# A change to a kernel

A Trainium2 kernel in raw Bass. Each change is traced through the code before it is run; then its result is given, and at the end why.

## The inputs

From the reference program:

~~~python
D_MODEL = 1024
BATCH = 1
SEQ = 256
DEPTH = 2
LRU_WIDTH = 512
LRU_BLOCKS = 8
LRU_BLOCK = LRU_WIDTH // LRU_BLOCKS
LRU_C = 8.0
CONV_WIDTH = 4
RWKV_HEADS = 8
RWKV_HEAD = 64
RWKV_WIDTH = RWKV_HEADS * RWKV_HEAD
W_LORA = 64
A_LORA = 64
G_LORA = 128
LN_X_EPS = 1e-5 * RWKV_HEAD
MLSTM_HEADS = 8
MLSTM_HEAD = 128
MLSTM_WIDTH = MLSTM_HEADS * MLSTM_HEAD
MLSTM_CHUNK = 128
D_FF = 2816
N_EXPERTS = 8
TOP_K = 2
EXPERT_BLOCK = 256
RMS_EPS = 1e-6
EVEN_IN = 2 * LRU_WIDTH + 3 * RWKV_WIDTH + W_LORA + A_LORA + G_LORA
ODD_IN = 2 * MLSTM_WIDTH + 2 * MLSTM_HEADS
kernel_name = 'hybrid_rglru_rwkv7_mlstm_moe'
~~~

The reference program's inputs, by name, type and shape:

~~~text
x: float32 [1, 256, 1024]
l0_norm_mix: float32 [1024]
l0_w_in: float32 [1024, 2816]
l0_conv_w: float32 [4, 512]
l0_conv_b: float32 [512]
l0_gate_a_w: float32 [8, 64, 64]
l0_gate_a_b: float32 [512]
l0_gate_x_w: float32 [8, 64, 64]
l0_gate_x_b: float32 [512]
l0_lru_lambda: float32 [512]
l0_shift_mu: float32 [1792]
l0_w0: float32 [512]
l0_w_up: float32 [64, 512]
l0_a0: float32 [512]
l0_a_up: float32 [64, 512]
l0_g_up: float32 [128, 512]
l0_k_k: float32 [512]
l0_k_a: float32 [512]
l0_r_k: float32 [8, 64]
l0_ln_x_w: float32 [512]
l0_ln_x_b: float32 [512]
l0_w_out: float32 [1024, 1024]
l0_norm_ffn: float32 [1024]
l0_ffn_w1: float32 [1024, 2816]
l0_ffn_w3: float32 [1024, 2816]
l0_ffn_w2: float32 [2816, 1024]
l1_norm_mix: float32 [1024]
l1_w_in: float32 [1024, 2064]
l1_conv_w: float32 [4, 1024]
l1_conv_b: float32 [1024]
l1_wq: float32 [8, 128, 128]
l1_wk: float32 [8, 128, 128]
l1_wv: float32 [8, 128, 128]
l1_ig_b: float32 [8]
l1_fg_b: float32 [8]
l1_mh_norm_w: float32 [1024]
l1_w_out: float32 [1024, 1024]
l1_norm_ffn: float32 [1024]
l1_router: float32 [1024, 8]
l1_moe_w1: float32 [8, 1024, 2816]
l1_moe_w3: float32 [8, 1024, 2816]
l1_moe_w2: float32 [8, 2816, 1024]
final_norm: float32 [1024]
~~~

## The kernel

This version passes the check below. Parts that the changes do not touch are left out, as marked.

~~~python
from contextlib import ExitStack
import numpy as np
import concourse.bass as bass
from concourse import mybir
ALU = mybir.AluOpType
ACT = mybir.ActivationFunctionType
AX = mybir.AxisListType
F32 = mybir.dt.float32
I32 = mybir.dt.int32
U32 = mybir.dt.uint32
U8 = mybir.dt.uint8
P = 128
T = 256
D = 1024
KD = D // P
CH = T // P
F = 2816
NF = F // P
RS = NF // 2
GROUPS = [(0, 4), (4, 8), (8, 11)]
E = 8
HD = 64
L = 64
NC = T // L
LV = 6
DECAY = float(np.exp(-0.5))
SLOTS = 96
PASSES = -(-T // SLOTS)
HALF = F // 2
QN = HALF // 4
NB = QN // 32
STAGES = 2 * E
UNITS = STAGES * KD
TILES = STAGES * NB
USLOTS = 9
DSLOTS = 7
GATHERS = ((0, 2), (2, 5), (5, 8))
VECS = {}
NV = 0
# ... lines 40 to 46 left out
EPS, MEAN_D, ONES, BLK, IDENT, MEAN_H, BLKM, SU, IU, IOTA, ROWS = [2 * (i > 0) + P * (i - (i > 0)) for i in range(11)]
MASKS, LOW, EYE = ROWS + P, ROWS + 2 * P, ROWS + 2 * P + (LV - 1) * L
NCONST = EYE + L
# ... lines 50 to 77 left out
def hybrid_rglru_rwkv7_mlstm_moe(nc, A, out):
    ctx = ExitStack()
    with ctx:
        def sb(name, shape, dt=F32):
            return ctx.enter_context(nc.sbuf_tensor(name, shape, dt))
        def sem(name):
            return ctx.enter_context(nc.semaphore(name))
        REG = RS * D
        W = sb("W", [P, 3 * REG])
        RA, RB, RC = 0, REG, 2 * REG
        x = sb("x", [P, KD, T])
        xn = sb("xn", [P, KD, T])
        SN = 12900
        S = sb("S", [P, SN])
# ... lines 92 to 95 left out
        rs = sb("rs", [P, T])
        ps = ctx.enter_context(nc.psum_tensor("ps", [P, 8, 512], F32))
        def view(buf, start, pattern, /, **dims):
            n = 1
            for v in dims.values():
                n *= v
            return buf[:, start:start + n].rearrange(pattern, **dims)
        def col(name, j):
            return vec[:, VECS[name] + j:VECS[name] + j + 1]
        def con(at, rows=slice(0, P), n=P):
            return cf[rows, at:at + n]
        WIN_BLOCKS = [(20, 2), (12, 4), (8, 4), (0, 4), (16, 4), (4, 4)]
# ... lines 108 to 119 left out
        def take(n):
            nonlocal at
            at += n
            assert at <= SN
            return at - n
# ... lines 125 to 127 left out
        AR = view(S, take(2048), "p (j c a t) -> p j c a t", j=4, c=NC, a=2, t=L)
# ... lines 129 to 141 left out
        KB = RA + 2048
# ... lines 143 to 147 left out
        XX = view(W, RA, "p (q x j t) -> p q x j t", q=4, x=2, j=4, t=L)
        NR = view(W, KB, "p (q j a t) -> p q j a t", q=4, j=4, a=2, t=L)
        RBt = view(W, KB + 2048, "p (q j t) -> p q j t", q=4, j=4, t=L)
        M = view(W, KB + 3072, "p (q j t) -> p q j t", q=4, j=4, t=L)
        Z = view(W, KB + 4096, "p (q j t) -> p q j t", q=4, j=4, t=L)
        ML = view(W, KB + 5120, "p (l q j t) -> p l q j t", l=LV - 1, q=4, j=4, t=L)
        RHS = view(W, KB + 5120, "p (c u j v) -> p c u j v", c=CH, u=2, j=4, v=HD)
# ... lines 155 to 157 left out
        ST = view(W, KB + 11264, "p (c j v) -> p c j v", c=NC - 1, j=4, v=HD)
        XB = KB + 12288
# ... lines 160 to 162 left out
        U = view(W, XB + 6144, "p (c u j v) -> p c u j v", c=CH, u=2, j=4, v=HD)
# ... lines 164 to 166 left out
        OMM = misc[:, 48:62]
        OKA = misc[:, 62:66]
        DSC = misc[:, 66:82].rearrange("p (j c) -> p j c", j=4)
        w1r = view(W, RA, "p (k n) -> p k n", k=KD, n=RS * P)
        w3r = view(W, RB, "p (k n) -> p k n", k=KD, n=RS * P)
        w2r = view(W, RC, "p (s n) -> p s n", s=RS, n=D)
        sil0 = view(S, 0, "p (b t) -> p b t", b=4, t=T)
        hid0 = view(S, 1024, "p (b t) -> p b t", b=4, t=T)
        wxm = view(W, RA, "p (k n) -> p k n", k=KD, n=D)
        wgt = view(W, RA + KD * D, "p (k n) -> p k n", k=KD, n=16)
        sel = W[0:8, RA + KD * D + 128:RA + KD * D + 128 + 8 * P].rearrange("p (h n) -> p h n", h=8)
        wz = view(W, RB, "p (k n) -> p k n", k=KD, n=D)
        wo1 = view(W, RC, "p (k n) -> p k n", k=KD, n=D)
        wqkv = view(W, RC + KD * D, "p (a h n) -> p a h n", a=3, h=8, n=P)
        q1 = view(W, RA, "p (h t) -> p h t", h=8, t=T)
# ... lines 182 to 192 left out
        CN = view(S, take(512), "p (b t) -> p b t", b=2, t=T)
# ... lines 194 to 208 left out
        SG = view(S, take(E * T), "p (e t) -> p e t", e=E, t=T)
        OH = view(S, take(CH * E * SLOTS), "p (c e s) -> p c e s", c=CH, e=E, s=SLOTS)
        xtok = xn[:, :, :].rearrange("p (c k) t -> p c (k t)", c=CH)
        UN = 2 * 4 * QN
# ... lines 213 to 228 left out
        in_w1, in_w3, in_w2 = in_u[0:3], in_u[3:6], in_u[6:9]
        U_BASE, D_BASE = 2, 1
# ... lines 231 to 233 left out
        sq_done, mean_done, root_done, xn_done = sem("sq_done"), sem("mean_done"), sem("root_done"), sem("xn_done")
# ... lines 235 to 238 left out
        z_done, sg_done, am_done, a_done, g_done, g_out, cum_done, e_done = [sem(n) for n in
            ("z_done", "sg_done", "am_done", "a_done", "g_done", "g_out", "cum_done", "e_done")]
        lam_exp, sp4_done, lgelu = sem("lam_exp"), sem("sp4_done"), sem("lgelu")
        conv0, lgate, lgate_out, lth, lroot, y_lru = [sem(n) for n in
            ("conv0", "lgate", "lgate_out", "lth", "lroot", "y_lru")]
        ops_done, tr_done, tr_out, pair_done, pair_out, xt_init, m_raw, low_done, scaled = [sem(n) for n in
            ("ops_done", "tr_done", "tr_out", "pair_done", "pair_out", "xt_init", "m_raw", "low_done", "scaled")]
        zmm, zcp, xmm, xcp = sem("zmm"), sem("zcp"), sem("xmm"), sem("xcp")
        nv_done, nv_out, u_done, u_out, st_done, st_out, y_done, y_out = [sem(n) for n in
            ("nv_done", "nv_out", "u_done", "u_out", "st_done", "st_out", "y_done", "y_out")]
        ln_mm, ln_c, ln_sq, ln_root, bonus_mm, y_rw = [sem(n) for n in
            ("ln_mm", "ln_c", "ln_sq", "ln_root", "bonus_mm", "y_rw")]
        wo_done, res_done = sem("wo_done"), sem("res_done")
        up_done, silu_done, hid_done, down_done = [sem(n) for n in ("up_done", "silu_done", "hid_done", "down_done")]
        gt_done, p1, rows_in, row_g, row_m, rows_done, gtr_done, gtok_out = [sem(n) for n in
            ("gt_done", "p1", "rows_in", "row_g", "row_m", "rows_done", "gtr_done", "gtok_out")]
        xm_out, z_out, conv1, xc_done, qkv_done, qk_out, kv_out = [sem(n) for n in
            ("xm_out", "z_out", "conv1", "xc_done", "qkv_done", "qk_out", "kv_out")]
        bc_done, kq_done, dlog_done, exp_done, masked, wts_done, enm_out, qsc_done, kw_done = [sem(n) for n in
            ("bc_done", "kq_done", "dlog_done", "exp_done", "masked", "wts_done", "enm_out", "qsc_done", "kw_done")]
        cn_done, cn_out, sT_done, nd_done, h_done, hsq_done, hm_done, hroot_done, y1_done = [sem(n) for n in
            ("cn_done", "cn_out", "sT_done", "nd_done", "h_done", "hsq_done", "hm_done", "hroot_done", "y1_done")]
        lg_done, tk_done, tk_out, rt_exp_in, rt_exp, sel_done, pos_done, pos_out, slots_done, flag_done = [sem(n) for n in
            ("lg_done", "tk_done", "tk_out", "rt_exp_in", "rt_exp", "sel_done", "pos_done", "pos_out", "slots_done", "flag_done")]
        oh_done, ohg_done, sgt_done, sg_out = [sem(n) for n in ("oh_done", "ohg_done", "sgt_done", "sg_out")]
        m_u, m_silu, m_hid, m_ht, m_d, m_yout, m_sc, m_add, m_gather, m_xg = [sem(n) for n in
            ("m_u", "m_silu", "m_hid", "m_ht", "m_d", "m_yout", "m_sc", "m_add", "m_gather", "m_xg")]
        x_final, pos_shifted = sem("x_final"), sem("pos_shifted")
        SQ = {"mix0": 0, "ffn0": 1, "mix1": 2, "ffn1": 3, "final": 4}
        block = ctx.enter_context(nc.Block())
        TURNS = [("project", i) for i in range(10)] + [("gate", i) for i in range(4)] + [("project", 10)]
        PAIRS = []
# ... lines 271 to 273 left out
        SHIFTED = (0, 1, 2, 3, 4, 7, 8)
        MIXAT = {8 + i: i for i in range(4)} | {12 + i: 4 + i for i in range(4)} | {16 + i: 8 + i for i in range(4)} | {20: 12, 21: 13}
        def half(i):
            return slice(HD * i, HD * i + HD)
        @block.sync
        def _(sp):
# ... lines 280 to 287 left out
            def ring(w1, w3, w2, h, wait13, wait2):
                for g, (s0, s1) in enumerate(GROUPS):
                    c0, c1 = (RS * h + s0) * P, (RS * h + s1) * P
                    wait13(g)
                    sp.dma_start(w1r[:, :, s0 * P:s1 * P], w1[:, :, c0:c1]).then_inc(in_w1[g], 16)
                    sp.dma_start(w3r[:, :, s0 * P:s1 * P], w3[:, :, c0:c1]).then_inc(in_w3[g], 16)
                    wait2(g)
                    sp.dma_start(w2r[:, s0:s1, :], w2[:, RS * h + s0:RS * h + s1, :]).then_inc(in_w2[g], 16)
# ... lines 296 to 300 left out
            for g, (s0, s1) in enumerate(GROUPS):
                sp.dma_start(w1r[:, :, s0 * P:s1 * P], f1[:, :, s0 * P:s1 * P]).then_inc(in_w1[g], 16)
                sp.dma_start(w3r[:, :, s0 * P:s1 * P], f3[:, :, s0 * P:s1 * P]).then_inc(in_w3[g], 16)
            sp.wait_ge(wo_done, 4)
            for g, (s0, s1) in enumerate(GROUPS):
                sp.dma_start(w2r[:, s0:s1, :], f2[:, s0:s1, :]).then_inc(in_w2[g], 16)
            ring(f1, f3, f2, 1, lambda g: sp.wait_ge(up_done, GROUPS[g][1]),
                 lambda g: sp.wait_ge(down_done, GROUPS[g][1]))
            w = A["l1_w_in"].rearrange("(k p) n -> p k n", p=P)
            sp.wait_ge(up_done, NF)
            sp.dma_start(wgt, A["wgt"].rearrange("p (k n) -> p k n", k=KD)).then_inc(in_xm, 16)
            sp.dma_start(sel, A["sel"].rearrange("p (h n) -> p h n", h=8)).then_inc(in_xm, 16)
            sp.dma_start(wxm, w[:, :, 0:D]).then_inc(in_xm, 16)
            sp.dma_start(wz, w[:, :, D:2 * D]).then_inc(in_z, 16)
            sp.wait_ge(down_done, NF)
            sp.dma_start(wqkv, A["wqkv"].rearrange("p (a h n) -> p a h n", a=3, h=8)).then_inc(in_qkv, 16)
            sp.dma_start(wo1, A["l1_w_out"].rearrange("(k p) n -> p k n", p=P)).then_inc(in_wo1, 16)
            u13 = A["moe13"].rearrange("(u p) n -> u p n", p=P)
            u2 = A["moe2"].rearrange("(u p) n -> u p n", p=P)
            def load_u(n, u):
                sp.dma_start(w13[(UNITS * n + u) % USLOTS], u13[u].rearrange("p (w q n) -> p w q n", w=2, q=4)).then_inc(in_u[(UNITS * n + u) % USLOTS], 16)
            def load_d(n, v):
                sp.dma_start(w2t[(TILES * n + v) % DSLOTS], u2[v]).then_inc(in_d[(TILES * n + v) % DSLOTS], 16)
            def refill_up(n, g):
                for k in range(KD):
                    u = g * KD + k
                    if u + USLOTS < UNITS:
                        sp.wait_ge(m_u, UNITS * n + u + 1)
                        load_u(n, u + USLOTS)
            def refill_down(n, pair):
                for v in (2 * pair + DSLOTS, 2 * pair + 1 + DSLOTS):
                    if v < TILES:
                        sp.wait_ge(m_d, NB * E * n + pair + 1)
                        load_d(n, v)
            def refills(n):
                refill_up(n, 0)
                for e in range(E):
                    refill_up(n, 2 * e + 1)
                    for p in range(5):
                        refill_down(n, NB * e + p)
                    if e < E - 1:
                        refill_up(n, 2 * e + 2)
                    for p in range(5, NB):
                        refill_down(n, NB * e + p)
# ... lines 345 to 351 left out
            load_u(0, 0)
            sp.wait_ge(wo_done, 8)
            load_u(0, 8)
            sp.dma_start(wrt, A["wrt"].rearrange("p (k e) -> p k e", k=KD)).then_inc(in_rt, 16)
# ... lines 356 to 369 left out
            for k in range(KD):
                sp.wait_ge(xn_done, 4 * KD + k + 1)
                sp.dma_start(out[k * P:(k + 1) * P, :], xn[:, k, :]).then_inc(stored, 16)
            sp.wait_ge(stored, 16 * KD)
        @block.gpsimd
        def _(pool):
            n = [0]
            def step(ins):
                n[0] += 1
                ins.then_inc(pool_seq, 1)
                pool.wait_ge(pool_seq, n[0])
            nc.gpsimd.memset(lxp[:, :, 0:3], 0.0).then_inc(zeroed, 1)
            pool.wait_ge(in_con, 32)
            pool.wait_ge(proj, 1)
            nc.gpsimd.tensor_copy(XX[:, :, :, :, :].rearrange("p q x j t -> p (q x j) t"),
                                  con(EYE, n=L).unsqueeze(1).broadcast_to([P, 32, L])).then_inc(xt_init, 1)
            pool.wait_ge(e_done, 2)
            pool.wait_ge(ops_done, 1)
            for src, dst in ((Bm, Bs), (Kt, Ks)):
                nc.gpsimd.tensor_tensor(dst.rearrange("p j (c t) -> p (j c) t", c=NC), src[:, :, :].rearrange("p j (c t) -> p (j c) t", c=NC),
                                        DSC.rearrange("p j c -> p (j c)").unsqueeze(2).broadcast_to([P, 4 * NC, L]), ALU.mult).then_inc(scaled, 1)
            pool.wait_ge(m_raw, 2)
            for lv in range(2, LV):
                nc.gpsimd.tensor_tensor(ML[:, lv - 1].rearrange("p q j t -> p (q j) t"), M[:, :, :, :].rearrange("p q j t -> p (q j) t"),
                                        con(LOW + (lv - 1) * L, n=L).unsqueeze(1).broadcast_to([P, 16, L]), ALU.mult).then_inc(low_done, 1)
            pool.wait_ge(res_done, 16)
            nc.gpsimd.memset(xmp[:, :, 0:3], 0.0).then_inc(zeroed, 1)
            for h in range(8):
                pool.wait_ge(exp_done, h + 1)
                b = h % 2
                nc.gpsimd.tensor_tensor(dmat[:, b, :].rearrange("p (c t) -> p c t", c=CH), dmat[:, b, :].rearrange("p (c t) -> p c t", c=CH),
                                        con(IU).unsqueeze(1).broadcast_to([P, CH, P]), ALU.mult).then_inc(masked, 1)
        @block.tensor
        def _(pe):
            def mm(o, l, r, start, stop, **kw):
                return nc.tensor.matmul(o, l, r, start=start, stop=stop, **kw)
            def norm_mean(i, bank):
                for k in range(KD):
                    pe.wait_ge(sq_done, KD * i + k + 1)
                    ins = mm(ps[:, bank, 0:T], con(MEAN_D), xn[:, k, :], k == 0, k == KD - 1)
                ins.then_inc(mean_done, 1)
            pe.wait_ge(in_con, 32)
            norm_mean(0, 4)
            def drained(turn):
                kind, i = TURNS[turn]
                if kind == "gate":
                    pe.wait_ge(lgate_out, i + 1)
                elif i in SHIFTED:
                    pe.wait_ge(mixed, 2 * SHIFTED.index(i) + 2)
                else:
                    pe.wait_ge(lgact, 2 * (5, 6, 9, 10).index(i) + 2)
            def project(turn):
# ... lines 422 to 434 left out
            def lru_gate(turn):
                i = TURNS[turn][1]
                drained(turn - 4)
                for u in range(2):
                    j = 2 * (i % 2) + u
                    ins = mm(ps[:, turn % 4, u * T:(u + 1) * T], (gate_a, gate_x)[i // 2][:, j, :], xc0[:, j, :], True, True)
                ins.then_inc(lgate, 1)
# ... lines 442 to 459 left out
            def transposed(i, src):
                for c in range(CH):
                    for j in range(4):
                        ins = nc.tensor.transpose(ps[:, 4 + (2 * i + c) % 4, j * P:(j + 1) * P], src[:, j, c * P:(c + 1) * P], con(IDENT))
                    ins.then_inc(tr_done, 1)
# ... lines 465 to 473 left out
            pe.wait_ge(kk_sq, 1)
            pe.wait_ge(root_done, 1)
            for i in range(2):
                ins = mm(ps[:, 4 + i, :], con(BLK), tmp[:, 2 * i:2 * i + 2, :].rearrange("p j t -> p (j t)"), True, True)
# ... lines 478 to 539 left out
            def cols(c2, j):
                return slice(c2 * T + j * L, c2 * T + (j + 1) * L)
            def values_in(c2):
                for j in range(4):
                    for u in range(2):
                        for par in range(2):
                            ins = mm(ps[half(u), par, cols(c2, j)], NR[half(u), 2 * c2 + par, j, 0, :], Vt[half(u), c2, j, half(par)],
                                     c2 == 0 and j == 0, c2 == 0 and u == 0, skip_group_check=True)
                return ins
            def values_state(c):
                c2, u = divmod(c, 2)
                for j in range(4):
                    for par in range(2):
                        mm(ps[half(par), 4 + u, cols(c2, j)], Ktk[half(u), c2, j, half(par)], Vt[half(u), c2, j, half(par)],
                           c2 == 0 and j == 0, False, skip_group_check=True)
            def values_out(u):
                for c2 in range(CH):
                    for j in range(4):
                        for par in range(2):
                            mm(ps[half(par), 6 + u, cols(c2, j)], Vt[half(u), c2, j, half(par)], NR[half(u), 2 * c2 + par, j, 1, :],
                               c2 == 0 and j == 0, False, skip_group_check=True)
# ... lines 561 to 598 left out
            def project_out(w, ds, ks):
                for d in ds:
                    for k in ks:
                        ins = mm(ps[:, d // 2, (d % 2) * T:(d % 2 + 1) * T], w[:, k, d * P:(d + 1) * P],
                                 xn[:, k, :], k == 0 and d % 2 == 0, k == KD - 1, skip_group_check=True)
                    if d % 2 and ks[-1] == KD - 1:
                        ins.then_inc(wo_done, 1)
            pe.wait_ge(in_wo0, 16)
            pe.wait_ge(y_out, 2)
# ... lines 608 to 617 left out
                ins = mm(ps[:, 4 + i, :], con(BLKM), y0f[:, 2 * i:2 * i + 2, :].rearrange("p j t -> p (j t)"), True, True)
            ins.then_inc(ln_mm, 1)
            project_out(wo0, range(2, KD), range(4))
            for i in range(2):
                pe.wait_ge(y_rw, i + 1)
                project_out(wo0, range(KD), range(4 + 2 * i, 6 + 2 * i))
            norm_mean(1, 4)
            pe.wait_ge(root_done, 2)
            def up(f):
                h, s = divmod(f, RS)
                g = min(s // 4, 2)
                if s % 4 == 0:
                    pe.wait_ge(in_w1[g], 16 * (h + 1))
                    pe.wait_ge(in_w3[g], 16 * (h + 1))
                if f >= 4:
                    pe.wait_ge(hid_done, f - 3)
                for a, w in enumerate((w1r, w3r)):
                    for k in range(KD):
                        if f == 0 and a == 0:
                            pe.wait_ge(xn_done, KD + k + 1)
                        ins = mm(ps[:, 4 + f % 4, a * T:(a + 1) * T], w[:, k, s * P:(s + 1) * P], xn[:, k, :],
                                 k == 0, k == KD - 1)
                ins.then_inc(up_done, 1)
            def down(f):
                h, s = divmod(f, RS)
                if s % 4 == 0:
                    pe.wait_ge(in_w2[min(s // 4, 2)], 16 * (h + 1))
                pe.wait_ge(hid_done, f + 1)
                for d in range(KD):
                    ins = mm(ps[:, d // 2, (d % 2) * T:(d % 2 + 1) * T], w2r[:, s, d * P:(d + 1) * P], hid0[:, f % 4, :],
                             f == 0 and d % 2 == 0, f == NF - 1, skip_group_check=True)
                ins.then_inc(down_done, 1)
            up(0)
            up(1)
            pe.wait_ge(res_done, 8)
            for f in range(NF):
                if f + 2 < NF:
                    up(f + 2)
                down(f)
            norm_mean(2, 4)
            pe.wait_ge(in_xm, 48)
            for a in range(2):
                for k in range(KD):
                    if a == 0:
                        pe.wait_ge(xn_done, 2 * KD + k + 1)
                    ins = mm(ps[0:8, 5, a * T:(a + 1) * T], wgt[:, k, 8 * a:8 * a + 8], xn[:, k, :], k == 0, k == KD - 1)
            ins.then_inc(gt_done, 1)
            pe.wait_ge(res_done, 16)
            for i in range(8):
                w, c0 = (wxm, 2 * i * P) if i < 4 else (wz, (2 * i - 8) * P)
# ... lines 668 to 699 left out
            def spread(h):
                b0 = 4 * (h % 2)
                if h >= 2:
                    pe.wait_ge(enm_out, h - 1)
                    pe.wait_ge(qsc_done, h - 1)
                    pe.wait_ge(cn_out, h - 1)
                    pe.wait_ge(sT_done, h - 1)
                mm(ps[:, b0, :], sel[:, h, :], row[:, 2:4, :].rearrange("p n t -> p (n t)"), True, True)
                mm(ps[:, b0 + 1, 0:P], sel[:, h, :], row[:, 4, 0:P], True, True).then_inc(bc_done, 1)
                for c in range(CH):
                    ins = mm(ps[:, b0 + 2, c * P:(c + 1) * P], k1[:, h, c * P:(c + 1) * P], q1[:, h, c * P:(c + 1) * P], True, True)
                ins.then_inc(kq_done, 1)
# ... lines 712 to 761 left out
            def gather(n, i):
                e0, e1 = GATHERS[i]
                pe.wait_ge(oh_done, 2 * n + (1 if i == 0 else 2))
                o, w = (e1 - e0) * SLOTS, KD * n * len(GATHERS)
                for k in range(KD):
# ... lines 767 to 781 left out
            def scatter_matrices(n):
                pe.wait_ge(ohg_done, n + 1)
                for i in range(4):
                    if i >= 2:
                        pe.wait_ge(sg_out, 4 * n + i - 1)
                    for u in range(2):
                        for c in range(CH):
                            ins = nc.tensor.transpose(ps[:, 6 + i % 2, u * T + c * P:u * T + (c + 1) * P], OHg[:, 2 * i + u, c, :], con(IDENT))
                    ins.then_inc(sgt_done, 1)
            def scatter(n, e, r):
                if r == 0:
                    pe.wait_ge(m_yout, E * n + e + 1)
                if e == E - 1:
                    pe.wait_ge(m_add, 2 * (E * n + e))
                pe.wait_ge(m_hid, 3 * (STAGES * n + min(2 * e + 3, STAGES - 1)) + 1 + r)
                for d in range(4):
                    ins = mm(ps[:, 2 * r + d // 2, (d % 2) * T:(d % 2 + 1) * T], ye[:, (4 * r + d) * P:(4 * r + d + 1) * P],
                             SG[:, e, :], True, True)
                ins.then_inc(m_sc, 1)
            def up(n, g):
                e = g // 2
                if n or g:
                    pe.wait_ge(m_hid, 3 * (STAGES * n + g))
                if g >= 4 and g % 2 == 0:
                    pe.wait_ge(m_add, 2 * (E * n + e - 1))
                if g in (0, 4, 10):
                    pe.wait_ge(m_xg, 20 * n + {0: 4, 4: 12, 10: 20}[g])
                for k in range(KD):
                    u = UNITS * n + g * KD + k
                    pe.wait_ge(in_u[u % USLOTS], 16 * (U_BASE + u // USLOTS + 1))
                    for t in range(3):
                        for w in range(2):
                            for q in range(4):
                                ins = mm(ps[32 * q:32 * q + 32, 2 * t + w, 0:QN], xg[:, e, k, 32 * t:32 * t + 32],
                                         w13[u % USLOTS][:, w, q, :], k == 0, k == KD - 1)
                    ins.then_inc(m_u, 1)
# ... lines 818 to 836 left out
            def experts(n):
                gather(n, 0)
                up(n, 0)
                scatter_matrices(n)
                gather(n, 1)
                up(n, 1)
                gather(n, 2)
                pe.wait_ge(m_xg, 20 * n + 20)
                for p in range(5):
                    down(n, 0, p)
                for e in range(E):
                    if e < E - 1:
                        up(n, 2 * e + 2)
                    for p in range(5, NB):
                        down(n, e, p)
                    if e < E - 1:
                        up(n, 2 * e + 3)
                        for p in range(5):
                            down(n, e + 1, p)
                            if p in (1, 2):
                                scatter(n, e, p - 1)
                for r in range(2):
                    scatter(n, E - 1, r)
# ... lines 860 to 863 left out
            with pe.If(over != 0):
                for n in range(1, PASSES):
                    pe.wait_ge(m_add, 2 * E * n)
                    experts(n)
            norm_mean(4, 4)
        @block.scalar
        def _(act):
            n = [0]
            def step(ins):
                n[0] += 1
                ins.then_inc(act_seq, 1)
                act.wait_ge(act_seq, n[0])
            A_ = nc.scalar.activation
            act.dma_start(vec[:, :], A["vecs"]).then_inc(in_con, 16)
            act.dma_start(lm[:, :], A["lm"]).then_inc(in_late, 16)
            act.dma_start(gb[:, :], A["gb"]).then_inc(in_late, 16)
            def norm_squares(ready, each):
                for k in range(KD):
                    ready(k)
                    A_(xn[:, k, :], x[:, k, :], ACT.Square).then_inc(sq_done, 1)
            def norm_root(i, bank):
                A_(misc[:, 86:87], con(EPS, n=1), ACT.Sqrt)
                act.wait_ge(mean_done, i + 1)
                if i:
                    act.wait_ge(xn_done, KD * i)
                A_(rs[:, :], ps[:, bank, 0:T], ACT.Sqrt, bias=con(EPS, n=1)).then_inc(root_done, 1)
            act.wait_ge(in_x, 16)
            norm_squares(lambda k: None, None)
            act.wait_ge(in_con, 32)
            norm_root(0, 4)
            step(A_(SPM, vec[:, VECS["l0_lru_lambda"]:VECS["l0_lru_lambda"] + 4], ACT.Abs))
            A_(SPM, SPM, ACT.Exp, scale=-1.0).then_inc(lam_exp, 1)
            def shifted(i):
                act.wait_ge(proj, i + 1)
                act.wait_ge(omm_done, 1)
                for u in range(2):
                    m = MIXAT[PAIRS[i][2] + u]
                    A_(mix[:, m, :], ps[:, i % 4, u * T:(u + 1) * T], ACT.Copy, scale=OMM[:, m:m + 1]).then_inc(part, 1)
# ... lines 902 to 911 left out
            act.wait_ge(kk_ready, 1)
            A_(tmp[:, :, :], kk[:, :, :], ACT.Square).then_inc(kk_sq, 1)
            shifted(3)
            act.wait_ge(kk_sum, 1)
# ... lines 916 to 934 left out
            def m_copy(c2):
                act.wait_ge(pair_out, 3 * c2 + 3)
                for par in range(2):
                    ins = A_(M[:, 2 * c2 + par].rearrange("p j t -> p (j t)"), ps[:, 4 + 2 * c2 + par, 0:T], ACT.Copy)
                ins.then_inc(m_raw, 1)
# ... lines 940 to 977 left out
                A_(y0[:, :, :, u, :], ps[:, 6 + u, :].rearrange("p (c j t) -> p j c t", c=CH, j=4), ACT.Copy).then_inc(y_out, 1)
            act.wait_ge(ln_c, 1)
            A_(y0f[:, :, :], y1f[:, :, :], ACT.Square).then_inc(ln_sq, 1)
            act.wait_ge(ln_mm, 2)
            A_(y0f[:, :, :].rearrange("p j t -> p (j t)"), ps[:, 4:6, :].rearrange("p b n -> p (b n)"), ACT.Sqrt,
               bias=con(EPS + 1, n=1)).then_inc(ln_root, 1)
            act.wait_ge(wo_done, 4)
            norm_squares(lambda k: act.wait_ge(res_done, k + 1), None)
            norm_root(1, 4)
            for f in range(NF):
                act.wait_ge(up_done, f + 1)
                if f >= 4:
                    act.wait_ge(hid_done, f - 3)
                A_(sil0[:, f % 4, :], ps[:, 4 + f % 4, 0:T], ACT.Silu).then_inc(silu_done, 1)
            norm_squares(lambda k: act.wait_ge(res_done, 8 + k + 1), None)
            norm_root(2, 4)
            act.wait_ge(gt_done, 1)
            act.wait_ge(in_late, 32)
            A_(row[:, 0, :], ps[0:8, 5, 0:T], ACT.Identity, bias=gb[:, 0:1])
            A_(row[:, 1, :], ps[0:8, 5, T:2 * T], ACT.Identity, bias=gb[:, 1:2])
            step(A_(row[:, 2, :], ps[0:8, 5, T:2 * T], ACT.Abs, bias=gb[:, 1:2]))
# ... lines 999 to 1002 left out
            for j in range(8):
                act.wait_ge(conv1, j + 1)
                A_(xc1[:, j, :], xc1[:, j, :], ACT.Silu, bias=col("l1_conv_b", j)).then_inc(xc_done, 1)
            for i in range(4):
                act.wait_ge(p1, i + 5)
# ... lines 1008 to 1030 left out
            for i in range(4):
                act.wait_ge(h_done, 2 * i + 2)
                A_(xc1[:, 2 * i:2 * i + 2, :], h1[:, 2 * i:2 * i + 2, :], ACT.Square).then_inc(hsq_done, 1)
            A_(misc[:, 86:87], con(EPS, n=1), ACT.Sqrt)
            act.wait_ge(h_done, 8)
            for i in range(4):
                act.wait_ge(hm_done, i + 1)
                A_(q1[:, 2 * i:2 * i + 2, :], ps[:, i, :].rearrange("p (u t) -> p u t", u=2), ACT.Sqrt, bias=con(EPS, n=1)).then_inc(hroot_done, 1)
            act.wait_ge(wo_done, 8)
            norm_squares(lambda k: act.wait_ge(res_done, 16 + k + 1), None)
            norm_root(3, 4)
            act.wait_ge(tk_done, 4)
            for u in range(4):
                A_(xtok[:, u // 2, (u % 2) * 512:(u % 2 + 1) * 512], ps[:, u, :], ACT.Copy).then_inc(tk_out, 1)
            act.wait_ge(rt_exp_in, 1)
            A_(rt[:, 6, 0:2], rt[:, 6, 0:2], ACT.Exp).then_inc(rt_exp, 1)
            def gathered(n, i):
                e0, e1 = GATHERS[i]
                if i == 0:
                    for b in range(4):
                        act.wait_ge(m_gather, 20 * n + b + 1)
                        A_(xg[:, e0:e1, 2 * b:2 * b + 2, :].rearrange("p e k s -> p k e s"),
                           ps[:, b, 0:2 * (e1 - e0) * SLOTS].rearrange("p (k e s) -> p k e s", k=2, e=e1 - e0), ACT.Copy).then_inc(m_xg, 1)
                else:
                    for k in range(KD):
                        act.wait_ge(m_gather, 20 * n + 4 + 8 * (i - 1) + k + 1)
                        A_(xg[:, e0:e1, k, :], ps[:, 6 + k % 2, 0:(e1 - e0) * SLOTS].rearrange("p (e s) -> p e s", e=e1 - e0), ACT.Copy).then_inc(m_xg, 1)
            def scatter_matrices(n):
                for i in range(4):
                    act.wait_ge(sgt_done, 4 * n + i + 1)
                    A_(SG[:, 2 * i:2 * i + 2, :].rearrange("p e t -> p (e t)"), ps[:, 6 + i % 2, :], ACT.Copy).then_inc(sg_out, 1)
            def gate(n, g):
                act.wait_ge(m_u, KD * (STAGES * n + g + 1))
                for t in range(3):
                    i = 3 * (STAGES * n + g) + t
                    if i >= 2:
                        act.wait_ge(m_hid, i - 1)
                    A_(sil[:, i % 2, :], ps[:, 2 * t, 0:QN], ACT.Silu).then_inc(m_silu, 1)
            def expert_out(n, e):
                act.wait_ge(m_d, NB * (E * n + e + 1))
                if n or e:
                    act.wait_ge(m_sc, 2 * (E * n + e))
                for i in range(2):
                    for b2 in range(2):
                        ins = A_(ye[64 * b2:64 * b2 + 64, 512 * i:512 * (i + 1)], ps[64 * i:64 * i + 64, 6 + b2, :], ACT.Copy)
                ins.then_inc(m_yout, 1)
            def experts(n):
                gathered(n, 0)
                gate(n, 0)
                scatter_matrices(n)
                gathered(n, 1)
                gate(n, 1)
                gathered(n, 2)
                for e in range(E):
                    if e < E - 1:
                        gate(n, 2 * e + 2)
                    expert_out(n, e)
                    if e < E - 1:
                        gate(n, 2 * e + 3)
            experts(0)
            act.wait_ge(flag_done, 1)
            over = act.value_load(flag[0:1, 0:1], min_val=0, max_val=1)
            with act.If(over != 0):
                for turn in range(1, PASSES):
                    experts(turn)
            act.wait_ge(x_final, 1)
            norm_squares(lambda k: None, None)
            norm_root(4, 4)
        @block.vector
        def _(dve):
            V = nc.vector
            n = {}
            def step(ins, s=dve_seq):
                n[s.name] = n.get(s.name, 0) + 1
                ins.then_inc(s, 1)
                dve.wait_ge(s, n[s.name])
            def log1p_exp(y, s, s2, acc, top, out_scale, out):
                step(V.tensor_scalar(s, y, 2.0, None, ALU.add))
                step(V.reciprocal(s, s))
                step(V.tensor_tensor(s, y, s, ALU.mult))
                step(V.tensor_tensor(s2, s, s, ALU.mult))
                step(V.tensor_scalar(acc, s2, 1.0 / 17, None, ALU.mult))
                for d in (15, 13, 11, 9, 7, 5, 3):
                    step(V.scalar_tensor_tensor(acc, acc, 1.0 / d, s2, ALU.add, ALU.mult))
                step(V.scalar_tensor_tensor(acc, acc, 1.0, s, ALU.add, ALU.mult))
                step(V.scalar_tensor_tensor(acc, acc, 2.0, top, ALU.mult, ALU.add))
                step(V.tensor_scalar(out, acc, out_scale, None, ALU.mult))
            def normed(i, name, dst):
                dve.wait_ge(root_done, i + 1)
                step(V.reciprocal(rs[:, :], rs[:, :]))
                for k in range(KD):
                    V.scalar_tensor_tensor(dst[:, k, :], x[:, k, :], col(name, k), rs[:, :], ALU.mult, ALU.mult).then_inc(xn_done, 1)
            dve.wait_ge(in_con, 32)
            mu0 = VECS["l0_shift_mu"]
            V.tensor_scalar(OMM, vec[:, mu0:mu0 + 14], -1.0, 1.0, ALU.mult, ALU.add).then_inc(omm_done, 1)
            V.tensor_scalar(OKA, vec[:, VECS["l0_k_a"]:VECS["l0_k_a"] + 4], -1.0, 1.0, ALU.mult, ALU.add)
            dve.wait_ge(in_x, 16)
            normed(0, "l0_norm_mix", xn)
            lam = vec[:, VECS["l0_lru_lambda"]:VECS["l0_lru_lambda"] + 4]
            step(V.tensor_scalar(misc[:, 8:12], lam, -1.0, 0.0, ALU.mult, ALU.max))
            dve.wait_ge(lam_exp, 1)
            log1p_exp(SPM, misc[:, 12:16], misc[:, 16:20], misc[:, 20:24], misc[:, 8:12], 4.0, SP4)
            V.tensor_scalar(misc[:, 24:28], SP4, 1.0, None, ALU.mult).then_inc(sp4_done, 1)
            def shift(i):
                dve.wait_ge(part, 2 * SHIFTED.index(i) + 2)
                for u in range(2):
                    m = MIXAT[PAIRS[i][2] + u]
                    V.scalar_tensor_tensor(mix[:, m, 1:T], ps[:, i % 4, u * T:(u + 1) * T - 1],
                                           vec[:, mu0 + m:mu0 + m + 1], mix[:, m, 1:T], ALU.mult, ALU.add).then_inc(mixed, 1)
# ... lines 1140 to 1178 left out
            def conv(js):
                for j in js:
                    step(V.tensor_scalar(xc0[:, j, :], lxp[:, j, 3:259], col("l0_conv_w", 12 + j), col("l0_conv_b", j), ALU.mult, ALU.add))
                    for w in (2, 1, 0):
                        ins = V.scalar_tensor_tensor(xc0[:, j, :], lxp[:, j, w:w + T], col("l0_conv_w", 4 * w + j), xc0[:, j, :], ALU.mult, ALU.add)
                        step(ins, conv0 if (j, w) == (3, 0) else dve_seq)
# ... lines 1185 to 1216 left out
            for i, dst in enumerate((Vt, Vt, Bt, Bt)):
                dve.wait_ge(tr_done, i + 1)
                V.tensor_copy(dst[:, i % 2, :, :].rearrange("p j v -> p (j v)"), ps[:, 4 + i, :]).then_inc(tr_out, 1)
            dve.wait_ge(lgate_out, 4)
            step(V.tensor_tensor(li[:, :, :], li[:, :, :], xc0[:, :, :], ALU.mult))
# ... lines 1222 to 1224 left out
            def lru(part):
# ... lines 1226 to 1238 left out
                if part == 5:
                    dve.wait_ge(lgelu, 1)
                    V.tensor_tensor(xn[:, 0:4, :], xc0[:, :, :], gelu[:, :, :], ALU.mult).then_inc(y_lru, 1)
            for lv in range(1, LV):
                for q in range(4):
# ... lines 1244 to 1269 left out
            for i in range(2):
                j0 = slice(2 * i, 2 * i + 2)
                step(V.reciprocal(y0f[:, j0, :], y0f[:, j0, :]))
                step(V.tensor_tensor(y1f[:, j0, :], y1f[:, j0, :], y0f[:, j0, :], ALU.mult))
                for j in (2 * i, 2 * i + 1):
                    ins = V.tensor_scalar(y1f[:, j, :], y1f[:, j, :], col("l0_ln_x_w", j), col("l0_ln_x_b", j), ALU.mult, ALU.add)
                step(ins)
                step(V.tensor_tensor(y1f[:, j0, :], y1f[:, j0, :], v_[:, j0, :], ALU.add))
                V.tensor_tensor(xn[:, 4 + 2 * i:6 + 2 * i, :], y1f[:, j0, :], gate_rw[:, j0, :], ALU.mult).then_inc(y_rw, 1)
            def residual(k0, done, count):
                for d in range(4):
                    dve.wait_ge(done, count(d))
                    for u in range(2):
                        V.tensor_tensor(x[:, 2 * d + u, :], x[:, 2 * d + u, :], ps[:, d, u * T:(u + 1) * T], ALU.add).then_inc(res_done, 1)
            residual(0, wo_done, lambda d: d + 1)
            normed(1, "l0_norm_ffn", xn)
            for f in range(NF):
                dve.wait_ge(silu_done, f + 1)
                if f >= 4:
                    dve.wait_ge(down_done, f - 3)
                V.tensor_tensor(hid0[:, f % 4, :], sil0[:, f % 4, :], ps[:, 4 + f % 4, T:2 * T], ALU.mult).then_inc(hid_done, 1)
            residual(8, down_done, lambda d: NF)
            normed(2, "l1_norm_mix", xn)
            dve.wait_ge(rows_in, 1)
            step(V.tensor_scalar(row[:, 6, :], row[:, 1, :], -1.0, 0.0, ALU.mult, ALU.max))
# ... lines 1295 to 1316 left out
            def normalised(h):
                b0, s = 4 * (h % 2), h % 2
                dve.wait_ge(nd_done, h + 1)
                dve.wait_ge(enm_out, h + 1)
                step(V.tensor_tensor(den[:, s, :], enm[:, s, :], ps[:, b0 + 3, T:2 * T], ALU.max))
                step(V.scalar_tensor_tensor(den[:, s, :], ps[:, b0 + 3, T:2 * T], -1.0, den[:, s, :], ALU.mult, ALU.max))
                step(V.reciprocal(den[:, s, :], den[:, s, :]))
                V.tensor_tensor(h1[:, h, :], den[:, s, :], ps[:, b0 + 3, 0:T], ALU.mult).then_inc(h_done, 1)
            def exponent(h):
                b0, s = 4 * (h % 2), h % 2
                dve.wait_ge(bc_done, h + 1)
                if h >= 2:
                    dve.wait_ge(masked, h - 1)
                for c in range(CH):
                    ins = V.tensor_scalar(dlog[:, s, c * P:(c + 1) * P], ps[:, b0, c * P:(c + 1) * P], gtok[:, c, h:h + 1], 0.0, ALU.subtract, ALU.max)
                ins.then_inc(dlog_done, 1)
                V.tensor_tensor(qsc[:, s, :], q1[:, h, P:T], ps[:, b0 + 1, 0:P], ALU.mult).then_inc(qsc_done, 1)
# ... lines 1334 to 1336 left out
            for h in range(8):
                b0, s = 4 * (h % 2), h % 2
                dve.wait_ge(wts_done, h + 1)
                V.tensor_scalar(kw[:, s, :], kt1[:, h, 0, :], wts[:, h:h + 1], None, ALU.mult).then_inc(kw_done, 1)
                dve.wait_ge(masked, h + 1)
                dve.wait_ge(kq_done, h + 1)
# ... lines 1343 to 1383 left out
            def gather_matrices(n):
                for e in range(E):
                    for c in range(CH):
                        ins = V.tensor_scalar(OH[:, c, e, :], con(IOTA, n=SLOTS), rt[:, 14 + c, e:e + 1], None, ALU.is_equal)
                    if e in (1, E - 1):
                        ins.then_inc(oh_done, 1)
                for e in range(E):
                    for c in range(CH):
                        ins = V.tensor_scalar(OHg[:, e, c, :], con(ROWS), rt[:, 14 + c, e:e + 1], rt[:, 8 + c, e:e + 1], ALU.is_equal, ALU.mult)
                ins.then_inc(ohg_done, 1)
            def add(n, e, r):
                dve.wait_ge(m_sc, 2 * (E * n + e) + r + 1)
                V.tensor_tensor(x[:, 4 * r:4 * r + 4, :].rearrange("p d t -> p (d t)"), x[:, 4 * r:4 * r + 4, :].rearrange("p d t -> p (d t)"),
                                ps[:, 2 * r:2 * r + 2, :].rearrange("p b n -> p (b n)"), ALU.add).then_inc(m_add, 1)
            def hidden(n, g):
                e, h = divmod(g, 2)
                for t in range(3):
# ... lines 1401 to 1406 left out
                    if t == 0:
                        if g == 0:
                            dve.wait_ge(sgt_done, 4 * (n + 1))
                        if g >= 2:
                            dve.wait_ge(m_d, NB * (E * n + e - 1) + (NB if h else 6))
                    V.transpose(hidT[:, h, t, :], hid).then_inc(m_ht, 1)
            def experts(n):
                hidden(n, 0)
                hidden(n, 1)
                for e in range(E):
                    if e < E - 1:
                        hidden(n, 2 * e + 2)
                        hidden(n, 2 * e + 3)
                    for r in range(2):
                        add(n, e, r)
# ... lines 1422 to 1434 left out
    def a(name):
        return np.asarray(i[name])
# ... lines 1437 to 1464 left out
def kernel(**inputs):
    import concourse.bacc as bacc
    from concourse.bass_utils import run_bass_kernel_spmd
    nc = bacc.Bacc("TRN2", target_bir_lowering=False, num_devices=1)
    arrays = {f"in_{k}": v for k, v in inputs_of(inputs).items()}
    A = {k[3:]: nc.dram_tensor(k, v.shape, mybir.dt.from_np(v.dtype), kind="ExternalInput").ap() for k, v in arrays.items()}
    out = nc.dram_tensor("out_T", (D, T), F32, kind="ExternalOutput").ap()
    hybrid_rglru_rwkv7_mlstm_moe(nc, A, out)
    r = run_bass_kernel_spmd(nc, [arrays], core_ids=[0])
    return np.ascontiguousarray(r.results[0]["out_T"].T).reshape(1, T, D)
~~~

## The check

Each version is built for the chip and then run in the instruction-level simulator with its race detector on. The run must end, and the outputs must be finite and agree with the reference within bounds. A version can fail by a data race, a semaphore race, a deadlock, NaN or inf, wrong values, a read of memory that it has not written, or a refusal by the build. The simulator fills memory that was never written with NaN and refuses most reads of bytes that still belong to an earlier tile.

## Change 1, to the kernel above

~~~diff
--- before.py
+++ after.py
@@ -172,6 +172,8 @@
         w2r = view(W, RC, "p (s n) -> p s n", s=RS, n=D)
         sil0 = view(S, 0, "p (b t) -> p b t", b=4, t=T)
         hid0 = view(S, 1024, "p (b t) -> p b t", b=4, t=T)
+        xw0 = view(S, 2048, "p (k t) -> p k t", k=KD, t=T)
+        sq0 = view(S, 4096, "p (k t) -> p k t", k=KD, t=T)
         wxm = view(W, RA, "p (k n) -> p k n", k=KD, n=D)
         wgt = view(W, RA + KD * D, "p (k n) -> p k n", k=KD, n=16)
         sel = W[0:8, RA + KD * D + 128:RA + KD * D + 128 + 8 * P].rearrange("p (h n) -> p h n", h=8)
@@ -250,6 +252,7 @@
             ("ln_mm", "ln_c", "ln_sq", "ln_root", "bonus_mm", "y_rw")]
         wo_done, res_done = sem("wo_done"), sem("res_done")
         up_done, silu_done, hid_done, down_done = [sem(n) for n in ("up_done", "silu_done", "hid_done", "down_done")]
+        xw_done, raw_out = sem("xw_done"), sem("raw_out")
         gt_done, p1, rows_in, row_g, row_m, rows_done, gtr_done, gtok_out = [sem(n) for n in
             ("gt_done", "p1", "rows_in", "row_g", "row_m", "rows_done", "gtr_done", "gtok_out")]
         xm_out, z_out, conv1, xc_done, qkv_done, qk_out, kv_out = [sem(n) for n in
@@ -403,10 +406,10 @@
         def _(pe):
             def mm(o, l, r, start, stop, **kw):
                 return nc.tensor.matmul(o, l, r, start=start, stop=stop, **kw)
-            def norm_mean(i, bank):
+            def norm_mean(i, bank, squares=xn):
                 for k in range(KD):
                     pe.wait_ge(sq_done, KD * i + k + 1)
-                    ins = mm(ps[:, bank, 0:T], con(MEAN_D), xn[:, k, :], k == 0, k == KD - 1)
+                    ins = mm(ps[:, bank, 0:T], con(MEAN_D), squares[:, k, :], k == 0, k == KD - 1)
                 ins.then_inc(mean_done, 1)
             pe.wait_ge(in_con, 32)
             norm_mean(0, 4)
@@ -621,8 +624,15 @@
             for i in range(2):
                 pe.wait_ge(y_rw, i + 1)
                 project_out(wo0, range(KD), range(4 + 2 * i, 6 + 2 * i))
-            norm_mean(1, 4)
-            pe.wait_ge(root_done, 2)
+            def up_unscaled(f):
+                pe.wait_ge(in_w1[0], 16)
+                pe.wait_ge(in_w3[0], 16)
+                for k in range(KD):
+                    pe.wait_ge(xw_done, k + 1)
+                    for a, w in enumerate((w1r, w3r)):
+                        ins = mm(ps[:, 4 + f, a * T:(a + 1) * T], w[:, k, f * P:(f + 1) * P], xw0[:, k, :],
+                                 k == 0 and a == 0, k == KD - 1, skip_group_check=True)
+                ins.then_inc(up_done, 1)
             def up(f):
                 h, s = divmod(f, RS)
                 g = min(s // 4, 2)
@@ -633,7 +643,7 @@
                     pe.wait_ge(hid_done, f - 3)
                 for a, w in enumerate((w1r, w3r)):
                     for k in range(KD):
-                        if f == 0 and a == 0:
+                        if f == 2 and a == 0:
                             pe.wait_ge(xn_done, KD + k + 1)
                         ins = mm(ps[:, 4 + f % 4, a * T:(a + 1) * T], w[:, k, s * P:(s + 1) * P], xn[:, k, :],
                                  k == 0, k == KD - 1)
@@ -647,9 +657,11 @@
                     ins = mm(ps[:, d // 2, (d % 2) * T:(d % 2 + 1) * T], w2r[:, s, d * P:(d + 1) * P], hid0[:, f % 4, :],
                              f == 0 and d % 2 == 0, f == NF - 1, skip_group_check=True)
                 ins.then_inc(down_done, 1)
-            up(0)
-            up(1)
+            up_unscaled(0)
+            norm_mean(1, 7, sq0)
+            up_unscaled(1)
             pe.wait_ge(res_done, 8)
+            pe.wait_ge(root_done, 2)
             for f in range(NF):
                 if f + 2 < NF:
                     up(f + 2)
@@ -877,10 +889,10 @@
             act.dma_start(vec[:, :], A["vecs"]).then_inc(in_con, 16)
             act.dma_start(lm[:, :], A["lm"]).then_inc(in_late, 16)
             act.dma_start(gb[:, :], A["gb"]).then_inc(in_late, 16)
-            def norm_squares(ready, each):
+            def norm_squares(ready, squares=xn):
                 for k in range(KD):
                     ready(k)
-                    A_(xn[:, k, :], x[:, k, :], ACT.Square).then_inc(sq_done, 1)
+                    A_(squares[:, k, :], x[:, k, :], ACT.Square).then_inc(sq_done, 1)
             def norm_root(i, bank):
                 A_(misc[:, 86:87], con(EPS, n=1), ACT.Sqrt)
                 act.wait_ge(mean_done, i + 1)
@@ -888,7 +900,7 @@
                     act.wait_ge(xn_done, KD * i)
                 A_(rs[:, :], ps[:, bank, 0:T], ACT.Sqrt, bias=con(EPS, n=1)).then_inc(root_done, 1)
             act.wait_ge(in_x, 16)
-            norm_squares(lambda k: None, None)
+            norm_squares(lambda k: None)
             act.wait_ge(in_con, 32)
             norm_root(0, 4)
             step(A_(SPM, vec[:, VECS["l0_lru_lambda"]:VECS["l0_lru_lambda"] + 4], ACT.Abs))
@@ -981,15 +993,17 @@
             act.wait_ge(ln_mm, 2)
             A_(y0f[:, :, :].rearrange("p j t -> p (j t)"), ps[:, 4:6, :].rearrange("p b n -> p (b n)"), ACT.Sqrt,
                bias=con(EPS + 1, n=1)).then_inc(ln_root, 1)
-            act.wait_ge(wo_done, 4)
-            norm_squares(lambda k: act.wait_ge(res_done, k + 1), None)
-            norm_root(1, 4)
-            for f in range(NF):
+            norm_squares(lambda k: act.wait_ge(res_done, k + 1), sq0)
+            norm_root(1, 7)
+            for f in range(2):
+                act.wait_ge(raw_out, 2 * f + 1)
+                A_(sil0[:, f, :], sil0[:, f, :], ACT.Silu).then_inc(silu_done, 1)
+            for f in range(2, NF):
                 act.wait_ge(up_done, f + 1)
                 if f >= 4:
                     act.wait_ge(hid_done, f - 3)
                 A_(sil0[:, f % 4, :], ps[:, 4 + f % 4, 0:T], ACT.Silu).then_inc(silu_done, 1)
-            norm_squares(lambda k: act.wait_ge(res_done, 8 + k + 1), None)
+            norm_squares(lambda k: act.wait_ge(res_done, 8 + k + 1))
             norm_root(2, 4)
             act.wait_ge(gt_done, 1)
             act.wait_ge(in_late, 32)
@@ -1037,7 +1051,7 @@
                 act.wait_ge(hm_done, i + 1)
                 A_(q1[:, 2 * i:2 * i + 2, :], ps[:, i, :].rearrange("p (u t) -> p u t", u=2), ACT.Sqrt, bias=con(EPS, n=1)).then_inc(hroot_done, 1)
             act.wait_ge(wo_done, 8)
-            norm_squares(lambda k: act.wait_ge(res_done, 16 + k + 1), None)
+            norm_squares(lambda k: act.wait_ge(res_done, 16 + k + 1))
             norm_root(3, 4)
             act.wait_ge(tk_done, 4)
             for u in range(4):
@@ -1094,7 +1108,7 @@
                 for turn in range(1, PASSES):
                     experts(turn)
             act.wait_ge(x_final, 1)
-            norm_squares(lambda k: None, None)
+            norm_squares(lambda k: None)
             norm_root(4, 4)
         @block.vector
         def _(dve):
@@ -1115,9 +1129,12 @@
                 step(V.scalar_tensor_tensor(acc, acc, 1.0, s, ALU.add, ALU.mult))
                 step(V.scalar_tensor_tensor(acc, acc, 2.0, top, ALU.mult, ALU.add))
                 step(V.tensor_scalar(out, acc, out_scale, None, ALU.mult))
-            def normed(i, name, dst):
+            def inverse_root(i):
                 dve.wait_ge(root_done, i + 1)
                 step(V.reciprocal(rs[:, :], rs[:, :]))
+            def normed(i, name, dst):
+                if i != 1:
+                    inverse_root(i)
                 for k in range(KD):
                     V.scalar_tensor_tensor(dst[:, k, :], x[:, k, :], col(name, k), rs[:, :], ALU.mult, ALU.mult).then_inc(xn_done, 1)
             dve.wait_ge(in_con, 32)
@@ -1276,14 +1293,27 @@
                 step(ins)
                 step(V.tensor_tensor(y1f[:, j0, :], y1f[:, j0, :], v_[:, j0, :], ALU.add))
                 V.tensor_tensor(xn[:, 4 + 2 * i:6 + 2 * i, :], y1f[:, j0, :], gate_rw[:, j0, :], ALU.mult).then_inc(y_rw, 1)
-            def residual(k0, done, count):
+            def residual(k0, done, count, weight=None, dst=None):
                 for d in range(4):
                     dve.wait_ge(done, count(d))
                     for u in range(2):
                         V.tensor_tensor(x[:, 2 * d + u, :], x[:, 2 * d + u, :], ps[:, d, u * T:(u + 1) * T], ALU.add).then_inc(res_done, 1)
-            residual(0, wo_done, lambda d: d + 1)
-            normed(1, "l0_norm_ffn", xn)
-            for f in range(NF):
+                    for k in (2 * d, 2 * d + 1) if weight else ():
+                        dve.wait_ge(res_done, k0 + k + 1)
+                        V.tensor_scalar(dst[:, k, :], x[:, k, :], col(weight, k), None, ALU.mult).then_inc(xw_done, 1)
+            residual(0, wo_done, lambda d: d + 1, "l0_norm_ffn", xw0)
+            inverse_root(1)
+            for f in range(2):
+                dve.wait_ge(up_done, f + 1)
+                V.tensor_tensor(sil0[:, f, :], ps[:, 4 + f, 0:T], rs[:, :], ALU.mult).then_inc(raw_out, 1)
+                V.tensor_tensor(hid0[:, f, :], ps[:, 4 + f, T:2 * T], rs[:, :], ALU.mult).then_inc(raw_out, 1)
+                if f == 0:
+                    normed(1, "l0_norm_ffn", xn)
+            for f in range(2):
+                dve.wait_ge(silu_done, f + 1)
+                dve.wait_ge(raw_out, 2 * f + 2)
+                step(V.tensor_tensor(hid0[:, f, :], hid0[:, f, :], sil0[:, f, :], ALU.mult), hid_done)
+            for f in range(2, NF):
                 dve.wait_ge(silu_done, f + 1)
                 if f >= 4:
                     dve.wait_ge(down_done, f - 3)
~~~

### Trace

1. Hunks in order.
 - Views: `xw0` = S 2048..4096 and `sq0` = S 4096..6144, in fp32 columns.
 - Semaphores: `xw_done` and `raw_out` are new.
 - PE `norm_mean` takes a `squares` operand.
 - PE: `norm_mean(1, 4)` and its root wait are replaced. `up_unscaled(f)` writes bank 4+f, the xn wait in `up` moves from f=0 to f=2, norm 1 uses bank 7 and `sq0`, and `root_done, 2` is awaited after `res_done, 8`.
 - ACT `norm_squares` loses `each` and gains `squares`. `wo_done, 4` is removed, and Silu for f=0,1 runs in place on `sil0` after `raw_out`.
 - DVE: `inverse_root` is split from `normed`, `residual` also writes `xw0`, two rescale steps write `sil0`/`hid0`, and the two products step on `hid_done`.

2. Signature: does any call still pass None as `squares`? There are five norms. The calls for 0, 2, 3 and 4 are printed with the second argument dropped, and norm 1 passes `sq0`. The None default of `weight` makes the loop in `residual` iterate over `()`.

3. Arithmetic. The old form was sum_k w1[k,f]·(x·weight·rs). `rs` has the same value on every partition for token t, because MEAN_D is multiplied over partitions and the output is [P, T]. The scale therefore depends only on the free index t. It factors out of the contraction, and `ps[:, 4 + f, 0:T] * rs` gives the same number up to rounding. Silu is applied after scaling, on `sil0`. The up half goes scaled into `hid0` and is then multiplied by silu, which is the intended value.

4. PSUM flags in `up_unscaled`: start is set for k=0, a=0 only.
 - k=0, a=0 clears the bank's bits and overwrites columns 0..255.
 - k=0, a=1 has start False. Does it add to stale data? The Trainium skill's PSUM page says that `first_mm` clears the written bits over the whole 2 KiB bank in the written quadrants, so columns 256..511 have clear bits and are overwritten.
 - k=1..7 accumulate in both halves, with no second start in that bank. The last matmul, k=7, a=1, carries `up_done`, and matmuls complete in order.

5. Banks.
 - Bank 4, f=0: the prior printed reader is the ACT Sqrt of `ps[:, 4:6, :]` (`ln_root`). The DVE reciprocal of y0f follows it and leads to `y_rw`, and PE waited on `y_rw` 2. Bank 5 has the same chain.
 - Bank 7 for norm 1: ACT read it under `y_out`, and PE waited `y_out, 2`. Any bonus read there (lines partly left out) feeds y1f before `y_rw`.
 - Bank 7 is next written by up(3). The ACT root read precedes `root_done` 2, which PE awaits before the f loop.
 - Bank 4 is next written by up(4), which waits `hid_done` 1. DVE waited `raw_out` 2 before that product, so both reads of bank 4 are over. up(5) waits `hid_done` 2, behind `raw_out` 4.
 - Concurrent work is PE on bank 5, ACT on bank 7 and DVE on bank 4. These are separate banks, so no collision arises.

6. Progress.
 - DVE `residual`, d=0: `wo_done` 1, two adds take `res_done` to 2, waits for 1 and 2, two scales take `xw_done` to 2. d=3 ends with `res_done` 8 and `xw_done` 8. Each wait names an increment already issued on DVE.
 - PE: `up_unscaled(0)` needs `xw_done` 8 and then gives `up_done` 1.
 - ACT: squares from `res_done` 1..8 take `sq_done` from 8 to 16. PE `norm_mean(1)` waits 9..16 and gives `mean_done` 2. ACT needs `xn_done` 8, already reached, and gives `root_done` 2.
 - DVE: `inverse_root(1)`, then `up_done` 1, then `raw_out` 1 and 2, then xn with `xn_done` 9..16, then `up_done` 2 and `raw_out` 3 and 4.
 - PE: `up_unscaled(1)` depends on none of that. up(2) waits `xn_done` 9..16, which DVE issues before waiting for `up_done` 2.
 - ACT: Silu 0 at `raw_out` 1, Silu 1 at `raw_out` 3, giving `silu_done` 1 and 2. DVE products give `hid_done` 1 and 2, and down(0) and down(1) run. No cycle appears.

7. Counting: `step(..., hid_done)` keeps n["hid_done"] at 1 then 2, equal to the real values, since nothing printed increments it earlier. From f=2 plain increments carry it to 22. ACT f=2 waits `up_done` 3 and produces `silu_done` 3, which DVE f=2 awaits. `raw_out` has one producer, so its values 1..4 have fixed meanings.

8. Same-engine dependences on DVE.
 - `x` add to `xw0` scale: `dve.wait_ge(res_done, k0 + k + 1)` separates them.
 - `rs`: the reciprocal is stepped before all readers.
 - `hid0` raw to product: `raw_out, 2 * f + 2`.
 - `sil0` raw to ACT to DVE: `raw_out` then `silu_done`.

9. Removed waits. `act.wait_ge(wo_done, 4)` protected xn, which `project_out` was still reading, when squares went into xn. Squares now go to `sq0`, so is S 4096..6144 free at `res_done` 1? `res_done` 1 follows `wo_done` 1, which PE raises only after `y_rw` 2. Every mixer operand on PE, ACT and DVE feeds that chain, including y1f, v_ and gate_rw. The remaining tensor being read is `wo0`. Its view is left out, but the SP load of `w2r` over RC waits `wo_done, 4` while the w1/w3 loads do not, which fits `wo0` in W. The same chain covers `xw0`, and `sil0`/`hid0` now written by DVE.

10. xn overwrite by `normed(1)`: DVE waited `wo_done` 4 in `residual`, so all projection reads are done. PE first reads the new xn in up(2), k by k, and up(3) follows on the same queue. Pool cannot be touching S: its next work waits `res_done, 16`, which follows all 22 downs and hence all reads of `xw0` and `sq0`.

11. `rs` rewritten by norm_root(2): the last readers are the f=1 rescale steps. ACT itself waits for `res_done` 9..16, later than DVE's own `raw_out` 4 wait. The rewrite of `x` in `residual(8, ...)` follows `down_done` 22. PE had `sq_done` 16 before those, so ACT's reads of x are over.

12. Weights: `up_unscaled` waits `in_w1[0]` and `in_w3[0]` at 16, which also serves s=2,3 of group 0. up(4) waits group 1. The ring refill of group 0 waits `up_done` 4, reached only after all four uses. No weight read loses its guard.

13. Legality: each DVE rescale has one PSUM input and writes SBUF from partition 0. Two semaphores are added to about 113 visible in the printed lists plus the left-out ones. The total cannot be formed from the printed lines. `sq0` ends at 6144, under SN = 12900.

14. Weighing: no fault was found. The riskiest access is ACT's write of `sq0` at `res_done` 1 with the `wo_done, 4` wait gone. It is closed by `pe.wait_ge(y_rw, i + 1)` ahead of the projection that raises `wo_done`. Some risk remains in the unseen S layout. The forecast is that the version passes.

Verdict before the run: it passes the check (chance of passing: 88 in 100).

### Result

The version passed the check.

## Why change 1 passed

A near version failed with a data race:

~~~text
RaceCondition: Single-core race (core 0)
READ(S) without proper synchronization with prior op WRITE(S) which is DVE instruction #203, but this READ is only synchronized with DVE instructions through #202.
Prior Instruction I-19759 : DVE TensorTensor out=[dt.float32@S_set+1024:[[12900, 128], [1, 256]]] in=[dt.float32@ps_set+2304:[[4096, 128], [1, 256]], dt.float32@rs_set:[[256, 128], [1, 256]]] op=AluOpType.mult 
Current Instruction I-19773 : DVE TensorTensor wait:S[raw_out]>=1 out=[dt.float32@S_set+1024:[[12900, 128], [1, 256]]] in=[dt.float32@S_set+1024:[[12900, 128], [1, 256]], dt.float32@S_set:[[12900, 128], [1, 256]]] op=AluOpType.mult  update:S[hid_done]++1
~~~

From that version to this one:

~~~diff
--- before.py
+++ after.py
@@ -997,5 +997,5 @@
             norm_root(1, 7)
             for f in range(2):
-                act.wait_ge(raw_out, f + 1)
+                act.wait_ge(raw_out, 2 * f + 1)
                 A_(sil0[:, f, :], sil0[:, f, :], ACT.Silu).then_inc(silu_done, 1)
             for f in range(2, NF):
@@ -1307,10 +1307,10 @@
                 dve.wait_ge(up_done, f + 1)
                 V.tensor_tensor(sil0[:, f, :], ps[:, 4 + f, 0:T], rs[:, :], ALU.mult).then_inc(raw_out, 1)
-                V.tensor_tensor(hid0[:, f, :], ps[:, 4 + f, T:2 * T], rs[:, :], ALU.mult)
+                V.tensor_tensor(hid0[:, f, :], ps[:, 4 + f, T:2 * T], rs[:, :], ALU.mult).then_inc(raw_out, 1)
                 if f == 0:
                     normed(1, "l0_norm_ffn", xn)
             for f in range(2):
                 dve.wait_ge(silu_done, f + 1)
-                dve.wait_ge(raw_out, f + 1)
+                dve.wait_ge(raw_out, 2 * f + 2)
                 step(V.tensor_tensor(hid0[:, f, :], hid0[:, f, :], sil0[:, f, :], ALU.mult), hid_done)
             for f in range(2, NF):
~~~

The riskiest spot is the in-place product on `hid0`. Its raw half is written by one DVE instruction and read by a later one, with no `step` on the write. Both rescales carry `.then_inc(raw_out, 1)`, so `sil0[:, f, :]` brings `raw_out` to 2f+1 and `hid0[:, f, :]` to 2f+2. The line `dve.wait_ge(raw_out, 2 * f + 2)` therefore covers the second write, and ACT's `2 * f + 1` covers the first.

The near version incremented only after the `sil0` write and waited `f + 1`. The message names that pair: I-19759 writes S+1024 (`hid0`, f=0) from ps+2304, bank 4 columns 256 to 511, as DVE #203. I-19773 reads S+1024 after `raw_out>=1`, which proves completion only through #202.

The deciding rule comes from the message: a same-engine read on DVE needs a wait or an explicit drain that covers its own producer. The Trainium skill's VectorE page agrees that the DRAIN emitted after every DVE op does not make a same-engine read-after-write safe, but it also says that one intervening DVE op removes the staleness. Here the `normed` operations and the f=1 rescales stand between, so harm on a chip from the near version looks unlikely (not run).

The trace in hindsight. The forecast was right. Step 8 decided it, with "`hid0` raw to product: `raw_out, 2 * f + 2`", and step 7 supports it by counting one producer and values 1..4. Step 9 rested on left-out lines: the place of `wo0` was inferred from the load waits, and the claim that every mixer operand feeds the `y_rw` chain was partly unseen. Step 5 also rested on left-out lines for a bonus read of bank 7. The pass settles both for the simulator's race detector only.

To carry over. When a DVE producer is split into two writes and a later DVE instruction reads both results, check that the semaphore value awaited counts the last write it reads, not only the first one.
